# A change to a kernel

A Trainium2 kernel in raw Bass. Each change is traced through the code before it is run; then its result is given, and at the end why.

## The inputs

From the reference program:

~~~python
D_MODEL = 1024
BATCH = 1
SEQ = 512
DEPTH = 2
GRID_W = 64
Q_BLOCK = 128
HEAD_DIM = 64
EPS = 1e-6
A_HEADS = 8
A_KV_HEADS = 2
A_GROUP = A_HEADS // A_KV_HEADS
A_WIDTH = A_HEADS * HEAD_DIM
A_KV_WIDTH = A_KV_HEADS * HEAD_DIM
ROPE_THETA = 10000.0
B_WIDTH = D_MODEL // 2
B_GROUPS = 8
CONV_WIDTH = 31
EVEN_IN = A_WIDTH + 2 * A_KV_WIDTH + 2 * B_WIDTH
EVEN_MIX = A_WIDTH + B_WIDTH
C_HEADS = 8
C_HEAD_DIM = D_MODEL // (2 * C_HEADS)
C_WIDTH = 2 * C_HEADS * C_HEAD_DIM
ODD_IN = 3 * C_WIDTH
REL_BUCKETS = 32
REL_MAX_DIST = 128
MOE_GROUPS = 4
MOE_PER_GROUP = 8
MOE_EXPERTS = MOE_GROUPS * MOE_PER_GROUP
MOE_TOPK = 2
MOE_HIDDEN = 512
MOE_BLOCK = 128
N_EVEN = (DEPTH + 1) // 2
N_ODD = DEPTH // 2
kernel_name = 'hybrid_gqa_conformer_diffattn_hmoe_encoder'
_drawn_inputs = setup_inputs
def setup_inputs(seed: int = 0) -> dict:
    key = jax.random.key(seed)
    ks = jax.random.split(key, 32)
    f32 = jnp.float32
    def nrm(k, shape, scale):
        return jax.random.normal(k, shape, f32) * scale
    def gain(k, shape):
        return 1.0 + 0.02 * jax.random.normal(k, shape, f32)
    D = D_MODEL
    return {
        'x': jax.random.normal(ks[0], (BATCH, SEQ, D), f32),
        'norm_mix': gain(ks[1], (DEPTH, D)),
        'norm_ffn': gain(ks[2], (DEPTH, D)),
        'norm_final': gain(ks[3], (D,)),
        'ev_w_in': nrm(ks[4], (N_EVEN, D, EVEN_IN), D ** -0.5),
        'ev_q_norm': gain(ks[5], (N_EVEN, HEAD_DIM)),
        'ev_k_norm': gain(ks[6], (N_EVEN, HEAD_DIM)),
        'ev_conv_w': nrm(ks[7], (N_EVEN, CONV_WIDTH, B_WIDTH), CONV_WIDTH ** -0.5),
        'ev_conv_b': nrm(ks[8], (N_EVEN, B_WIDTH), 0.02),
        'ev_gn_g': gain(ks[9], (N_EVEN, B_WIDTH)),
        'ev_gn_b': nrm(ks[10], (N_EVEN, B_WIDTH), 0.02),
        'ev_w_out': nrm(ks[11], (N_EVEN, EVEN_MIX, D), EVEN_MIX ** -0.5),
        'od_w_in': nrm(ks[12], (N_ODD, D, ODD_IN), D ** -0.5),
        'od_lam_q1': nrm(ks[13], (N_ODD, C_HEAD_DIM), 0.1),
        'od_lam_k1': nrm(ks[14], (N_ODD, C_HEAD_DIM), 0.1),
        'od_lam_q2': nrm(ks[15], (N_ODD, C_HEAD_DIM), 0.1),
        'od_lam_k2': nrm(ks[16], (N_ODD, C_HEAD_DIM), 0.1),
        'od_subln': gain(ks[17], (N_ODD, 2 * C_HEAD_DIM)),
        'od_w_out': nrm(ks[18], (N_ODD, C_WIDTH, D), C_WIDTH ** -0.5),
        'rel_bias': nrm(ks[19], (REL_BUCKETS, C_HEADS), 0.5),
        'moe_w_group': nrm(ks[20], (DEPTH, D, MOE_GROUPS), D ** -0.5),
        'moe_b_group': nrm(ks[21], (DEPTH, MOE_GROUPS), 0.01),
        'moe_w_expert': nrm(ks[22], (DEPTH, D, MOE_EXPERTS), D ** -0.5),
        'moe_b_expert': nrm(ks[23], (DEPTH, MOE_EXPERTS), 0.01),
        'moe_w1': nrm(ks[24], (DEPTH, MOE_EXPERTS, D, MOE_HIDDEN), D ** -0.5),
        'moe_w3': nrm(ks[25], (DEPTH, MOE_EXPERTS, D, MOE_HIDDEN), D ** -0.5),
        'moe_w2': nrm(ks[26], (DEPTH, MOE_EXPERTS, MOE_HIDDEN, D), MOE_HIDDEN ** -0.5),
    }
def setup_inputs(seed=0):
    import zlib
    import numpy as np
    out = dict(_drawn_inputs(seed))
    spreads = {}
    factors = {'norm_final': 9.07,
     'ev_q_norm': 5.047,
     'ev_k_norm': 4.614,
     'moe_b_group': 15.189,
     'od_subln': 3.725,
     'moe_b_expert': 2.721}
    for name, (base, spread) in spreads.items():
        noise = np.random.default_rng([zlib.crc32(name.encode()), seed]).standard_normal(out[name].shape)
        drawn = base * np.exp(spread * noise) if base else spread * noise
        out[name] = __import__('jax').numpy.asarray(drawn.astype(out[name].dtype))
    for name, factor in factors.items():
        out[name] = (out[name] * factor).astype(out[name].dtype)
    return out
~~~

## The kernel

This version passes the check below. Parts that the changes do not touch are left out, as marked.

~~~python
import math
P = 128
T, D = 512, 1024
TT, KD = T // P, D // P
DEPTH = 2
HD = 64
A_HEADS, A_KV = 8, 2
A_HEADS_PER_KV = A_HEADS // A_KV
CONV_W = 31
C_HEADS = 8
NG, NPG, NE = 4, 8, 32
# ... lines 12 to 18 stand in the diff
NB_L0, NB_L1 = 6, 8
REL = 1024
RB_W = T + 3 * P
# ... lines 22 to 28 stand in the diff
C_W = _at
P_COLS = {}
_at = 0
for _n, _w in (("nmix", 2 * KD), ("nffn", 2 * KD), ("qn", HD), ("kn", HD), ("convw", 4 * CONV_W), ("convb", 4),
               ("gng", 4), ("gnb", 4), ("subln", 1), ("lam", 4 * HD), ("relb", 8),
               ("wr", 2 * KD * (NG + NE)), ("br", 2 * (NG + NE))):
    P_COLS[_n] = (_at, _w)
    _at += _w
P_W = _at
def build(nc, x, consts, params, bucket, norm_final, ev_w_in, ev_w_out, od_w_in, od_w_out, w1, w3, w2, out):
    import concourse.bass as bass
# ... lines 40 to 43 left out
    ALU, ACT, AX = mybir.AluOpType, mybir.ActivationFunctionType, mybir.AxisListType.X
    ctx = ExitStack()
    with ctx:
# ... lines 47 to 51 left out
            def take(self, name, shape, dt=F32):
                n = size_of[dt]
                for s in shape[1:]:
                    n *= s
                n = (n + 31) // 32 * 32
                t = nc.alloc_sbuf_tensor_at(name, shape, dt, offset=self.at)
                self.at += n
                assert self.at <= self.end, name
                return t
        KB = 1024
# ... lines 62 to 69 left out
        X = keep.take("X", [P, TT, D])
# ... lines 71 to 75 left out
        def cst(name):
            a, w = C_COLS[name]
            return CT[:, a:a + w]
        def par(name):
            a, w = P_COLS[name]
            return PR[:, a:a + w]
        rows = Region(rows_at, 16 * KB)
        HN = rows.take("HN", [P, TT, D])
        PT = Region(rows_at, 16 * KB).take("PT", [P, 2, TT, T])
        PT0 = Region(rows_at, 16 * KB).take("PT0", [P, 2, 2, TT, P])
        ropetmp = Region(rows_at, 16 * KB).take("ropetmp", [P, TT, 640])
        mw = Region(rows_at, 16 * KB)
# ... lines 88 to 98 stand in the diff
            W13.append(ring.take(f"w13_{s}", [P, 2, KD, FH]))
            W2.append(ring.take(f"w2_{s}", [P, FK, D]))
        hTf = Region(ring_at + 128 * KB, 16 * KB).take("hTf", [P, KD, T])
        YG = Region(ring_at + 96 * KB, 32 * KB).take("YG", [P, 2 * TT, D])
        gfin = Region(ring_at, 4 * KB).take("gfin", [P, D])
        m0 = Region(ring_at + 32 * KB, 112 * KB)
        hi0, lo0 = m0.take("hi0", [P, KD, T], F32R), m0.take("lo0", [P, KD, T], F32R)
# ... lines 106 to 109 left out
        sg0 = m0.take("sg0", [P, 4, T])
        hpad = m0.take("hpad", [P, 4, T + CONV_W - 1])
        kvT = sg0[:, 0:2, :]
        Wd = Region(ring_at, 16 * KB).take("Wd", [P, 4, CONV_W, 32])
        qT0 = m0.take("qT0", [P, 4, T])
        zeros = m0.take("zeros", [P, T])
        kT0 = m0.take("kT0", [P, A_KV, T])
# ... lines 117 to 119 left out
        hi1, lo1 = m1.take("hi1", [P, KD, T], F32R), m1.take("lo1", [P, KD, T], F32R)
        qT1 = m1.take("qT1", [P, 8, T])
# ... lines 122 to 137 left out
        slotsel = tl.take("slotsel", [P, 8, SLOT])
# ... lines 139 to 148 left out
        logT = sm.take("logT", [NG + NE, T])
# ... lines 150 to 164 left out
        keep2 = Region(keep.at, keep.end - keep.at)
        cbf = keep2.take("cbf", [P, 3, P], BF16)
        rk = keep2.take("rk", [P, 6, 8])
        wgt = keep2.take("wgt", [P, TT, 2])
        sloti = keep2.take("sloti", [P, 8], U32)
        idxI = keep2.take("idxI", [SLOT, NBLK + 1], U32)
        icol = keep2.take("icol", [SLOT, 1], U32)
# ... lines 172 to 180 stand in the diff
        y_dram = [nc.dram_tensor(f"y_dram{l}", (NBLK * SLOT, D), F32, kind="Internal").ap() for l in range(DEPTH)]
        line_dram = nc.dram_tensor("line_dram", (8, REL), F32, kind="Internal").ap()
        def sem(name):
            return ctx.enter_context(nc.semaphore(name))
        s_const, s_bkt, s_gfin = sem("s_const"), sem("s_bkt"), sem("s_gfin")
        s_x = [sem(f"s_x_{t}") for t in range(TT)]
        s_line_mm, s_line, s_line_st = sem("s_line_mm"), sem("s_line"), sem("s_line_st")
# ... lines 188 to 217 left out
        s_hnst, s_lgps, s_lgT, s_lgtr, s_rt, s_M, s_gexp, s_rank, s_cnt, s_nb, s_bst, s_sel, s_idx, s_tabs = (
            sem(n) for n in ("s_hnst", "s_lgps", "s_lgT", "s_lgtr", "s_rt", "s_M", "s_gexp", "s_rank", "s_cnt", "s_nb", "s_bst",
                             "s_sel", "s_idx", "s_tabs"))
        s_w13 = [[sem(f"s_w13_{l}_{s}") for s in range(RING)] for l in range(DEPTH)]
        s_w2 = [[sem(f"s_w2_{l}_{s}") for s in range(RING)] for l in range(DEPTH)]
        s_icol, s_xg, s_xtr, s_xT, s_g1, s_sg, s_h, s_htr, s_hT, s_g2, s_yev, s_yst = (
            sems2(n) for n in ("s_icol", "s_xg", "s_xtr", "s_xT", "s_g1", "s_sg", "s_h", "s_htr", "s_hT", "s_g2", "s_yev", "s_yst"))
# ... lines 225 to 252 left out
        def split_hi(act, G, k):
# ... lines 254 to 263 left out
            act.activation(chunked(whi[:, u % 4, 0:w], G, False), chunked(raw[:, c % 2, k % 4, 0:w], G, True), ACT.Copy).then_inc(s_uhi, 1)
# ... lines 265 to 273 left out
        def dense(pe, G, hi, lo, after=None, chunk=None):
# ... lines 275 to 279 left out
            for k in range(KD):
# ... lines 281 to 284 left out
                for a in range(n_banks):
                    b = bank_of(G, a)[:, :]
                    t = slice(a * P, a * P + P)
                    for n, (wp, xp) in enumerate(((whi, hi), (wlo, hi), (whi, lo))):
# ... lines 289 to 292 left out
                        last = pe.matmul(b, lhsT, rhs, start=(k == 0 and n == 0), stop=(k == KD - 1 and n == 2))
                    if k == KD - 1:
                        last.then_inc(s_gdone, 4 // n_banks)
                if k < KD - 1:
                    last.then_inc(s_used, 1)
# ... lines 298 to 302 left out
        def bcast(ap, n):
            return ap.unsqueeze(2).broadcast_to([ap.shape[0], ap.shape[1], n])
# ... lines 305 to 309 left out
        def _(sp):
# ... lines 311 to 322 left out
            def load_w2(l, s, e):
                src = slice(e, e + 1) if isinstance(e, int) else bass.ds(e, 1)
                sp.dma_start(W2[s][:, :, :].rearrange("p (c a) d -> p c (a d)", c=2),
                             w2[l, src].rearrange("e (c p a) d -> p (e c) (a d)", c=2, a=2)).then_inc(s_w2[l][s], 16)
            for l in range(DEPTH):
# ... lines 328 to 336 left out
                else:
                    tot = sp.snap(sp.value_load(blkI[0:1, NE:NE + 1], min_val=NE, max_val=NBLK))
                    sp.wait_ge(s_g2[0], tot)
# ... lines 340 to 363 left out
                if l == 0:
                    load_w2(0, 1, 1)
                sp.wait_ge(s_lgps, l + 1)
                sp.wait_ge(s_xg[l], 16)
                load_w2(l, 2, 2)
                sp.wait_ge(s_bst, 2 * l + 2)
# ... lines 370 to 376 stand in the diff
                with sp.Fori(1, NE // RING) as i:
                    for s in range(RING):
                        refill(s, sp.snap(i * RING + s))
                for e in range(NE // RING * RING, NE):
                    refill(e % RING, e)
            tot = sp.snap(sp.value_load(blkI[0:1, NE:NE + 1], min_val=NE, max_val=NBLK))
            sp.wait_ge(s_g2[1], tot)
            sp.dma_start(gfin[:, :], norm_final.rearrange("(a d) -> a d", a=1).broadcast_to([P, D])).then_inc(s_gfin, 16)
            sp.wait_ge(s_out, 16 * TT)
        @block.tensor
        def _(pe):
            ident = cst("ident")
            pe.wait_ge(s_const, 32)
            def transposes(i, after=None):
                for k in range(KD):
                    for t in range(TT):
                        if k == 0:
                            pe.wait_ge(s_hn, TT * i + t + 1)
                        last = pe.transpose(B[k][:, t * P:t * P + P], HN[:, t, k * P:k * P + P], ident)
                    last.then_inc(s_htps, 1)
                    if after and k in after:
                        after[k]()
            def mixer0():
# ... lines 400 to 405 left out
                def kv_transposes():
                    pe.wait_ge(s_line, 2)
                    for j in range(2):
                        pe.wait_ge(s_kvT, j + 1)
                        for t in range(TT):
                            last = pe.transpose(B[6 + j][:, t * P:t * P + P], kvT[:, j, t * P:t * P + P], ident)
                        last.then_inc(s_kvtr, 1)
# ... lines 413 to 417 left out
                for w in range(CONV_W):
                    for i in range(4):
                        for j in range(4):
                            last = pe.matmul(B[i][32 * j:32 * j + 32, :], Wd[32 * i:32 * i + 32, j, w, :], hpad[32 * i:32 * i + 32, j, w:w + T],
                                             start=w == 0, stop=w == CONV_W - 1)
                last.then_inc(s_convd, 1)
                def qk_transposes(chunk, bank):
                    for t in range(TT):
                        last = pe.transpose(bank[:, t * P:t * P + P], zqk[:, t, chunk * P:chunk * P + P], ident)
                    last.then_inc(s_qktr, 1)
# ... lines 428 to 430 left out
                for c in range(4):
                    pe.wait_ge(s_cev, c + 1)
                    pe.matmul(B[c][:, :], cst("blk64"), sg0[:, c, :], start=True, stop=True).then_inc(s_gmean, 1)
                N = A_HEADS // 2 * TT
                def scores(n):
                    j, qt = n // TT, n % TT
                    for o in range(2):
                        rows_ = slice(o * HD, o * HD + HD)
                        last = pe.matmul(B[4 + 2 * (n % 2) + o][:, :], qT0[rows_, j, qt * P:qt * P + P],
                                         kT0[rows_, 2 * j // A_HEADS_PER_KV, :], start=True, stop=True)
                    last.then_inc(s_s[0], 1)
# ... lines 442 to 446 left out
                for c in range(4):
                    pe.wait_ge(s_gsq, c + 1)
                    pe.matmul(B[c][:, :], cst("blk64"), P0[:, c // 2, c % 2, :], start=True, stop=True).then_inc(s_gvar, 1)
                pe.wait_ge(s_qT, 4)
                for n in range(1, N + 3):
# ... lines 452 to 456 left out
                    if 0 <= m < N:
                        for o in range(2):
# ... lines 459 to 463 left out
                            for kt in range(TT):
                                last = pe.transpose(B[o][:, kt * P:kt * P + P], P0[:, m % 2, o, kt * P:kt * P + P], ident)
                            last.then_inc(s_tr[0], 1)
                    m = n - 3
                    if m >= 0:
# ... lines 469 to 473 left out
                        for kt in range(TT):
                            for o in range(2):
                                last = pe.matmul(B[2 + j % 2][o * HD:o * HD + HD, qt * P:qt * P + P], v0[:, kt, kv * HD:kv * HD + HD],
                                                 PT0[:, m % 2, o, kt, :], start=kt == 0, stop=kt == TT - 1)
                        last.then_inc(s_o[0], 1)
# ... lines 479 to 481 left out
            def mixer1():
# ... lines 483 to 488 left out
                def head_output(h, kts):
                    for kt in kts:
# ... lines 491 to 494 left out
                        last = pe.matmul(B[6][:, :], v1[:, kt, h * P:h * P + P], PT[:, h % 2, kt, :],
                                         start=kt == 0, stop=kt == TT - 1)
                    if kt == TT - 1:
                        last.then_inc(s_o[1], 1)
                def mean_squares(h):
# ... lines 500 to 502 left out
                    pe.matmul(B[7][:, :], cst("mean128"), osq[:, :], start=True, stop=True).then_inc(s_ms, 1)
                N = C_HEADS * TT
                for n in range(N + 4):
# ... lines 506 to 515 left out
                    if 0 <= m < N:
# ... lines 517 to 519 left out
                        for kt in range(TT):
                            last = pe.transpose(B[4 + m % 2][:, kt * P:kt * P + P], Am[:, m % 2, kt * P:kt * P + P], ident)
                        last.then_inc(s_tr[1], 1)
# ... lines 523 to 530 left out
            def router(l):
# ... lines 532 to 539 left out
                for t in range(TT):
                    last = pe.transpose(B[1][:, t * 64:t * 64 + NG + NE], logT[:, t * P:t * P + P], ident[0:NG + NE, 0:NG + NE])
                last.then_inc(s_lgtr, 1)
                pe.wait_ge(s_M, l + 1)
                pe.wait_ge(s_cbf, 3)
                for t in range(TT):
                    for u in range(t + 1):
                        last = pe.matmul(B[2][:, t * NE:t * NE + NE], cbf[:, 0 if u == t else 1, :], Mb[:, u, :],
                                         start=u == 0, stop=u == t)
                last.then_inc(s_rank, 1)
                for t in range(TT):
                    last = pe.matmul(B[3][0:NE, 0:1], Mb[:, t, :], cbf[:, 1, 0:1], start=t == 0, stop=t == TT - 1)
                last.then_inc(s_cnt, 1)
                pe.wait_ge(s_nb, l + 1)
                pe.matmul(B[4][:, 0:NE + 1], nbb[:, :], cbf[0:NE, 2, 0:NE + 1], start=True, stop=True).then_inc(s_cnt, 1)
                pe.wait_ge(s_sel, l + 1)
                for j in range(8):
                    last = pe.matmul(B[5][0:SLOT, 0:NBLK + 1], slotsel[:, j, :], blksel[:, j, :], start=j == 0, stop=j == 7)
                last.then_inc(s_idx, 1)
            def experts(l):
                pe.wait_ge(s_tabs, l + 1)
                def row_transposes():
                    pe.transpose(B[0][:, 0:P], xg2[:, 0:P], ident)
# ... lines 563 to 572 stand in the diff
                    b1 = pe.snap(pe.value_load(blkI[0:1, at(e + 1)], min_val=1, max_val=NBLK))
# ... lines 574 to 598 stand in the diff
                with pe.Fori(0, NE // RING) as i:
                    use = pe.snap(i + 1)
                    for s in range(RING):
                        expert(pe.snap(i * RING + s), s, use)
                for e in range(NE // RING * RING, NE):
                    expert(e, e % RING, e // RING + 1)
            for l in range(DEPTH):
# ... lines 606 to 609 left out
        def _(act):
            def rms(i, ready):
                if i:
                    act.activation(tabw[:, 0:1], cst("eps6"), ACT.Ln)
# ... lines 614 to 619 left out
                act.activation(stats[:, 4:8], stats[:, 0:4], ACT.Ln, scale=1.0 / D, bias=cst("eps6")).then_inc(s_sq, 1)
# ... lines 621 to 638 left out
            def mixer0():
# ... lines 640 to 642 left out
                for j in range(2):
                    act.wait_ge(s_line_mm, j + 1)
                    act.activation(line[:, j * 512:j * 512 + 512], B[6 + j][0:8, :], ACT.Copy).then_inc(s_line, 1)
# ... lines 646 to 648 left out
                def kv():
                    for a in range(2):
                        act.wait_ge(s_gdone, 4 + 2 * a + 2)
                        act.activation(kvT[:, a, :], B[4 + a][:, :], ACT.Copy).then_inc(s_kvT, 1)
# ... lines 653 to 656 left out
                def head_rstd():
                    act.wait_ge(s_zss, 1)
                    act.activation(ssq[:, :], ssq[:, :], ACT.Ln, scale=1.0 / HD, bias=cst("eps6")).then_inc(s_zsq, 1)
# ... lines 660 to 666 left out
                def queries(j, bank):
                    act.wait_ge(s_qktr, j + 2)
                    act.activation(qT0[:, j, :], bank[:, :], ACT.Copy).then_inc(s_qT, 1)
# ... lines 670 to 675 left out
                for c in range(4):
                    act.wait_ge(s_gvar, c + 1)
                    act.activation(hpad[:, c, 0:T], B[c][:, :], ACT.Ln, bias=cst("eps5")).then_inc(s_grs, 1)
                for c in range(4):
                    act.wait_ge(s_grs, c + 1)
                    act.activation(hpad[:, c, 0:T], hpad[:, c, 0:T], ACT.Exp, scale=-0.5).then_inc(s_gnr, 1)
                N = A_HEADS // 2 * TT
                for n in range(N + 3):
# ... lines 684 to 692 left out
                    if 0 <= m < N:
                        for o in range(2):
# ... lines 695 to 697 left out
                            act.activation(PT0[:, m % 2, o, :, :], B[o][:, :].rearrange("p (k q) -> p k q", k=TT), ACT.Copy).then_inc(s_pt[0], 1)
                    if n >= 6 and n % 4 == 2:
                        j = (n - 6) // 4
                        act.wait_ge(s_o[0], 4 * j + 4)
                        act.activation(hi0[:, j, :], B[2 + j % 2][:, :], ACT.Copy).then_inc(s_cathi[0], 1)
# ... lines 703 to 706 left out
                for c in range(4):
                    act.wait_ge(s_gy, c + 1)
                    act.activation(hi0[:, 4 + c, :], hpad[:, c, 0:T], ACT.Copy).then_inc(s_cathi[0], 1)
                splits(4, ks=range(4, KD))
                splits(5)
            def mixer1():
# ... lines 713 to 729 left out
                for n in range(N + 12):
                    if n >= 11 and n % TT == 3 and n < N + 8:
# ... lines 732 to 735 left out
                        act.activation(osb[:, h % 3, :], B[6][:, :], ACT.Copy).then_inc(s_osb, 1)
# ... lines 737 to 742 left out
                    if 0 <= m < N:
# ... lines 744 to 747 left out
                        act.activation(PT[:, h % 2, :, qt * P:qt * P + P], B[4 + m % 2][:, :].rearrange("p (k q) -> p k q", k=TT),
                                       ACT.Copy).then_inc(s_pt[1], 1)
# ... lines 750 to 757 left out
                    if n >= 13 and n % TT == 1:
# ... lines 759 to 762 left out
                        act.activation(msum[:, h % 2, :], B[7][:, :], ACT.Copy).then_inc(s_ors, 1)
                        if h % 2:
                            act.wait_ge(s_ors, h + 1)
                            act.activation(msum[:, :, :], msum[:, :, :], ACT.Ln, bias=cst("eps5")).then_inc(s_oln, 1)
                            act.wait_ge(s_oln, h // 2 + 1)
                            act.activation(msum[:, :, :], msum[:, :, :], ACT.Exp, scale=-0.5).then_inc(s_orms, 1)
                    if n >= 19 and n % (2 * TT) == 3:
                        for h in range((n - 19) // TT, (n - 19) // TT + 2):
                            act.wait_ge(s_on, h + 1)
                            act.activation(hi1[:, h, :], osb[:, h % 3, :], ACT.Copy, scale=lamt[:, 7:8]).then_inc(s_cathi[1], 1)
                splits(12, ks=range(4, KD))
                splits(13)
            def router(l):
# ... lines 776 to 778 left out
                for k in range(1, KD, 2):
                    act.wait_ge(s_htps, KD * i + k + 1)
                    act.activation(hTf[:, k, :], B[k][:, :], ACT.Copy, scale=par("nffn")[:, l * KD + k:l * KD + k + 1]).then_inc(s_hfa, 1)
                act.wait_ge(s_lgps, l + 1)
                act.activation(logT[:, :], B[0][0:NG + NE, :], ACT.Copy).then_inc(s_lgT, 1)
                act.wait_ge(s_rt, 2 * l + 1)
                act.activation(r4[:, 8:12, :].rearrange("p a b -> p (a b)"), g8[:, :, 0:4], ACT.Exp).then_inc(s_gexp, 1)
                act.wait_ge(s_rt, 2 * l + 2)
                act.activation(r4[:, 5, :], r4[:, 4, :], ACT.Exp).then_inc(s_gexp, 1)
            def experts(l):
                act.wait_ge(s_bst, 2 * l + 2)
                tot = act.snap(act.value_load(blkI[0:1, NE:NE + 1], min_val=NE, max_val=NBLK))
                act.activation(r4[:, 11, :], r4[:, 4, :], ACT.Copy).then_inc(s_yev[l], 1)
# ... lines 792 to 811 stand in the diff
                experts(l)
            rms(4, lambda t: (s_mo[1], 2 * (t + 1)))
            for t in range(TT):
                act.wait_ge(s_hn, 4 * TT + t + 1)
                act.dma_start(out[0, t * P:t * P + P, :], HN[:, t, :]).then_inc(s_out, 16)
        @block.vector
        def _(dve):
            dve.wait_ge(s_const, 32)
            lp = par("lam").rearrange("p (j d) -> p j d", j=4)
            for j in range(2):
                dve.tensor_tensor_reduce(out=(ssum, rsum)[j][:, :], in0=lp[:, 2 * j, :], in1=lp[:, 2 * j + 1, :], scale=1.0, scalar=0.0,
                                         op0=ALU.mult, op1=ALU.add, accum_out=lamt[:, j:j + 1]).then_inc(s_lam, 1)
            for j, name in enumerate(("tri", "ones", "triexp")):
                w = C_COLS[name][1]
                dve.tensor_copy(cbf[:, j, 0:w], cst(name)).then_inc(s_cbf, 1)
            def normalise(i):
                dve.wait_ge(s_rstd, i + 1)
                for t in range(TT):
# ... lines 830 to 833 left out
                    dve.tensor_scalar(dst, src, stats[:, 8 + t:9 + t], None, ALU.mult).then_inc(s_hn, 1)
            def mixer_input(i, l, hi, lo):
                for k in range(KD):
                    dve.wait_ge(s_hi, KD * (i // 2) + k + 1)
                    dve.scalar_tensor_tensor(out=lo[:, k, :], in0=B[k][:, :], scalar=par("nmix")[:, l * KD + k:l * KD + k + 1],
                                             in1=hi[:, k, :].bitcast(F32), op0=ALU.mult, op1=ALU.subtract).then_inc(s_lo, 1)
# ... lines 840 to 857 left out
            def mixer0():
# ... lines 859 to 864 left out
                dve.tensor_scalar(lamt[:, 5:6], lamt[:, 4:5], LAM_INIT, None, ALU.add).then_inc(s_lam, 1)
                dve.tensor_scalar(lamt[:, 7:8], par("subln"), 1.0 - LAM_INIT, None, ALU.mult).then_inc(s_lam, 1)
# ... lines 867 to 871 left out
                def head_squares():
                    dve.wait_ge(s_zsq, 1)
                    dve.tensor_reduce(ssq[:, :], ropetmp[:, :, :].rearrange("p t (h d) -> p (t h) d", d=HD), AX, ALU.add).then_inc(s_zss, 1)
                def head_scale():
                    dve.wait_ge(s_zrs, 1)
                    z3 = zqk[:, :, :].rearrange("p t (h d) -> p (t h) d", d=HD)
                    dve.tensor_tensor(z3, z3, bcast(ssq[:, :], HD), ALU.mult).then_inc(s_zn, 1)
# ... lines 879 to 884 left out
                for t in range(TT):
                    for j, (a, n) in enumerate(((0, A_HEADS), (A_HEADS, A_KV))):
                        v = rope_in[:, t, a:a + n, :]
                        g = gc[:, j, t, :].unsqueeze(1).broadcast_to([P, n, HD])
                        dve.tensor_tensor(v, v, g, ALU.mult).then_inc(s_zn, 1)
                dve.wait_ge(s_zn, 9)
                dve.tensor_tensor(zqk[:, :, :], zqk[:, :, :], ropetmp[:, :, :], ALU.add).then_inc(s_rope, 1)
# ... lines 892 to 900 left out
                def normalise_p(m):
                    for i in (2 * m, 2 * m + 1):
# ... lines 903 to 905 left out
                        dve.tensor_scalar(P0[:, m % 2, i % 2, :], P0[:, m % 2, i % 2, :], rsum[:, i:i + 1], None, ALU.mult).then_inc(s_pn[0], 1)
# ... lines 907 to 909 left out
                for n in range(N):
                    dve.wait_ge(s_s[0], n + 1)
                    dve.tensor_reduce(mx[:, 2 * n:2 * n + 2], BB[:, 4 + 2 * (n % 2):6 + 2 * (n % 2), :], AX, ALU.max).then_inc(s_mx[0], 1)
                    dve.wait_ge(s_mx[0], n + 1)
                    dve.tensor_scalar(nmx[:, 2 * n:2 * n + 2], mx[:, 2 * n:2 * n + 2], -HD ** -0.5, None, ALU.mult).then_inc(s_nmx[0], 1)
                    if n >= 1:
                        normalise_p(n - 1)
                    if 2 <= n < 6:
                        c = n - 2
                        dve.wait_ge(s_gnr, 4)
                        dve.tensor_tensor(sg0[:, c, :], sg0[:, c, :], hpad[:, c, 0:T], ALU.mult).then_inc(s_gnr, 1)
# ... lines 921 to 925 left out
                for c in range(4):
                    dve.wait_ge(s_cathi[0], 4 + c + 1)
                    dve.tensor_tensor(lo0[:, 4 + c, :], hpad[:, c, 0:T], hi0[:, 4 + c, :].bitcast(F32), ALU.subtract).then_inc(s_cat[0], 1)
# ... lines 929 to 932 left out
            def mixer1():
# ... lines 934 to 943 left out
                def difference(m):
# ... lines 945 to 953 left out
                    dve.scalar_tensor_tensor(out=Am[:, m % 2, :], in0=Pm[:, m % 2, 0, :], scalar=rsum[:, i:i + 1],
                                             in1=Pm[:, m % 2, 1, :], op0=ALU.mult, op1=ALU.subtract).then_inc(s_pn[1], 1)
                def head_norm(h):
                    dve.wait_ge(s_orms, h // 2 + 1)
                    dve.tensor_tensor(osb[:, h % 3, :], osb[:, h % 3, :], msum[:, h % 2, :], ALU.mult).then_inc(s_on, 1)
                def head_lo(h):
                    dve.wait_ge(s_cathi[1], h + 1)
                    dve.scalar_tensor_tensor(out=lo1[:, h, :], in0=osb[:, h % 3, :], scalar=lamt[:, 7:8], in1=hi1[:, h, :].bitcast(F32),
                                             op0=ALU.mult, op1=ALU.subtract).then_inc(s_cat[1], 1)
# ... lines 963 to 969 left out
                for n in range(N):
# ... lines 971 to 983 left out
                    dve.tensor_scalar(nmx[:, 2 * n:2 * n + 2], mx[:, 2 * n:2 * n + 2], -1.0, None, ALU.mult).then_inc(s_nmx[1], 1)
# ... lines 985 to 996 left out
            def router(l):
# ... lines 998 to 1009 left out
                def link(ins):
                    step[0] += 1
                    ins.then_inc(s_v, 1)
                    dve.wait_ge(s_v, step[0])
# ... lines 1014 to 1027 left out
                it = cst("iota")
# ... lines 1029 to 1034 left out
                for t in range(TT):
                    (link if t == TT - 1 else count)(dve.max(em[:, t, :], elg[:, t, :]))
                for t in range(TT):
                    (link if t == TT - 1 else count)(dve.max_index(ei[:, t, :], em[:, t, :], elg[:, t, :]))
                link(dve.tensor_copy(eid[:, :, :], ei[:, :, 0:2]))
                dve.tensor_tensor(r4[:, 4, :], em[:, :, 1], em[:, :, 0], ALU.subtract).then_inc(s_rt, 1)
                link(dve.scalar_tensor_tensor(out=eid[:, :, :], in0=bcast(gf, 2), scalar=float(NPG), in1=eid[:, :, :],
                                              op0=ALU.mult, op1=ALU.add))
                for j in range(2):
                    (link if j else count)(dve.tensor_tensor(OH[:, :, j, :], it[:, 0:NE].unsqueeze(1).broadcast_to([P, TT, NE]),
                                           bcast(eid[:, :, j], NE), ALU.is_equal))
                dve.tensor_tensor(Mb[:, :, :], OH[:, :, 0, :], OH[:, :, 1, :], ALU.add).then_inc(s_M, 1)
                dve.wait_ge(s_gexp, 2 * l + 1)
                link(dve.tensor_reduce(r4[:, 1, :], r4[:, 8:12, :].rearrange("p a b -> p (a b)").rearrange("p (t g) -> p t g", t=TT), AX, ALU.add))
                link(dve.reciprocal(r4[:, 2, :], r4[:, 1, :]))
                dve.wait_ge(s_gexp, 2 * l + 2)
                link(dve.tensor_scalar(r4[:, 6, :], r4[:, 5, :], 1.0, None, ALU.add))
                link(dve.reciprocal(r4[:, 7, :], r4[:, 6, :]))
                link(dve.tensor_tensor(wgt[:, :, 0], r4[:, 7, :], r4[:, 2, :], ALU.mult))
                link(dve.tensor_tensor(wgt[:, :, 1], wgt[:, :, 0], r4[:, 5, :], ALU.mult))
                dve.wait_ge(s_rank, l + 1)
                rp = B[2][:, 0:TT * NE].rearrange("p (t e) -> p t e", t=TT)
                for j in range(2):
                    (link if j else count)(dve.tensor_tensor(pk[:, :, j, :], OH[:, :, j, :], rp, ALU.mult))
# ... lines 1059 to 1073 stand in the diff
                link(dve.tensor_reduce(rk[:, 2, :], pk[:, :, :, :].rearrange("p t j e -> p (t j) e"), AX, ALU.add))
                link(dve.tensor_tensor(rk[:, 3, :], rk[:, 2, :], rk[:, 1, :], ALU.add))
                link(dve.scalar_tensor_tensor(out=rk[:, 4, :], in0=rk[:, 1, :], scalar=-float(SLOT), in1=rk[:, 0, :],
                                              op0=ALU.mult, op1=ALU.add))
# ... lines 1078 to 1084 stand in the diff
                    if t < TT - 1:
                        count(last)
                last.then_inc(s_sel, 1)
# ... lines 1088 to 1111 stand in the diff
                for t in range(TT):
                    for j in range(2):
                        dve.wait_ge(s_yg[2 * t + j], 16 * (l + 1))
                        if j:
                            dve.wait_ge(s_mo[l], 2 * t + 1)
                        dve.scalar_tensor_tensor(out=X[:, t, :], in0=YG[:, 2 * t + j, :], scalar=wgt[:, t, j:j + 1], in1=X[:, t, :],
                                                 op0=ALU.mult, op1=ALU.add).then_inc(s_mo[l], 1)
# ... lines 1119 to 1125 left out
            for t in range(TT):
                dve.scalar_tensor_tensor(out=HN[:, t, :], in0=X[:, t, :], scalar=stats[:, 8 + t:9 + t], in1=gfin[:, :],
                                         op0=ALU.mult, op1=ALU.mult).then_inc(s_hn, 1)
        @block.gpsimd
        def _(pool):
# ... lines 1131 to 1133 left out
            for j, g in enumerate(("qn", "kn")):
                pool.tensor_tensor(gc[:, j, :, :], cst("ropec").rearrange("p (t d) -> p t d", t=TT),
                                   par(g).unsqueeze(1).broadcast_to([P, TT, HD]), ALU.mult).then_inc(s_tab, 1)
# ... lines 1137 to 1139 left out
                for o in range(2):
                    pool.tensor_tensor(ov[:, :, :, o, :], sv[:, :, :, o, :], gv[:, :, 1 - o, :].unsqueeze(1).broadcast_to([P, TT, 2, 16]),
                                       ALU.mult).then_inc(s_tab2, 1)
            pool.tensor_tensor(Wd[:, :, :, :].rearrange("p j w c -> p (j w) c"), bcast(par("convw"), 32),
                               cst("dia32").unsqueeze(1).broadcast_to([P, 4 * CONV_W, 32]), ALU.mult).then_inc(s_wd, 1)
            pool.wait_ge(s_zn, 1)
            pool.wait_ge(s_tab2, 4)
            for t in range(TT):
                for j, (a, n) in enumerate(((0, A_HEADS), (A_HEADS, A_KV))):
# ... lines 1149 to 1151 left out
                    for o in range(2):
                        last = pool.tensor_tensor(dst[:, :, :, o, :], src[:, :, :, 1 - o, :],
                                                  tab[:, :, o, :].unsqueeze(1).broadcast_to([P, n, 2, 16]), ALU.mult)
            last.then_inc(s_r2, 1)
            pool.wait_ge(s_zero0, 2)
            for l in range(DEPTH):
                pool.dma_start(y_dram[l][NE * SLOT:NBLK * SLOT, :].rearrange("(p a) (h n) -> p (a h) n", p=P, n=T),
                               zeros[:, :].unsqueeze(1).broadcast_to([P, (NBLK - NE) * SLOT // P * D // T, T])).then_inc(s_y0, 16)
            def experts(l):
# ... lines 1161 to 1163 left out
                tot = pool.snap(pool.value_load(blkI[0:1, NE:NE + 1], min_val=NE, max_val=NBLK))
                pool.wait_ge(s_hnst, 16 * l + 16)
                more = pool.snap(tot + 1)
                with pool.Fori(0, more) as b:
                    pool.wait_ge(s_xT[l], b + 1)
                    pool.tensor_copy(icol[:, :], idxI[:, bass.ds(b, 1)]).then_inc(s_icol[l], 1)
                    pool.wait_ge(s_hnst, 16 * l + 16)
                    pool.wait_ge(s_icol[l], b + 1)
                    pool.indirect_dma_start(out=xg2[0:SLOT, :], out_offset=None, in_=hn_dram[l],
                                            in_offset=bass.IndirectOffsetOnAxis(ap=icol[:, :], axis=0)).then_inc(s_xg[l], 16)
                pool.wait_ge(s_yst[l], 32 * tot + 1)
                pool.tensor_tensor(passed[:, :], CT[:, 0:1], CT[:, 0:1], ALU.mult).then_inc(s_all, 1)
                pool.wait_ge(s_all, l + 1)
                pool.wait_ge(s_y0, 32)
                for j in range(2 * TT):
                    pool.indirect_dma_start(out=YG[:, j, :], out_offset=None, in_=y_dram[l],
                                            in_offset=bass.IndirectOffsetOnAxis(ap=sloti[:, j:j + 1], axis=0)).then_inc(s_yg[j], 16)
            experts(0)
            pool.wait_ge(s_rstd, 3)
            pool.memset(kz1[:, :, :, :], 0.0).then_inc(s_kzz, 1)
            pool.wait_ge(s_gfree[0], 4 * 4)
# ... lines 1185 to 1192 left out
def shape_constants():
    import numpy as np
    c = np.zeros((P, C_W), np.float32)
    def put(name, value):
        a, w = C_COLS[name]
        c[:, a:a + w] = value
    p = np.arange(P)
    put("ident", np.eye(P))
    put("blk64", (p[:, None] // 64 == p[None, :] // 64) / 64.0)
    put("mean128", 1.0 / P)
# ... lines 1203 to 1210 stand in the diff
    put("eps5", 1e-5)
    tok = np.arange(T)
    inv = 10000.0 ** (-np.arange(16) / 16.0)
    ang = np.concatenate([np.tile((tok // 64)[:, None] * inv, 2), np.tile((tok % 64)[:, None] * inv, 2)], axis=1)
    sign = np.tile(np.repeat([-1.0, 1.0], 16), 2)
    put("ropec", np.cos(ang).reshape(TT, P, HD).transpose(1, 0, 2).reshape(P, -1))
    put("ropes", (np.sin(ang) * sign).reshape(TT, P, HD).transpose(1, 0, 2).reshape(P, -1))
    rel = np.arange(REL) - (T - 1)
    n = np.abs(rel)
    f = np.float32
    large = 8 + (np.log(np.maximum(n, 1).astype(f) / f(8)) / f(math.log(128 / 8)) * f(8)).astype(np.int32)
    bucket = np.where(rel > 0, 16, 0) + np.where(n < 8, n, np.minimum(large, 15))
    onehot = (np.arange(32)[:, None] == bucket[None, :]).astype(np.float32)
    return c, np.ascontiguousarray(onehot[:, ::-1])
def pack_params(d):
    import numpy as np
    pr = np.zeros((P, P_W), np.float32)
    def put(name, value, rows=P):
        a, w = P_COLS[name]
        pr[:rows, a:a + w] = value
    put("nmix", d["norm_mix"].reshape(2, KD, P).transpose(2, 0, 1).reshape(P, -1))
    put("nffn", d["norm_ffn"].reshape(2, P, KD).transpose(1, 0, 2).reshape(P, -1))
    put("qn", d["ev_q_norm"][0][None])
# ... lines 1234 to 1261 left out
~~~

## The check

Each version is built for the chip and then run in the instruction-level simulator with its race detector on. The run must end, and the outputs must be finite and agree with the reference within bounds. A version can fail by a data race, a semaphore race, a deadlock, NaN or inf, wrong values, a read of memory that it has not written, or a refusal by the build. The simulator fills memory that was never written with NaN and refuses most reads of bytes that still belong to an earlier tile. The race detector takes semaphore waits and drains, with what follows from them, as order. Queue order serves between TensorE's matmuls and transposes, except in the row-tile case below; on another engine it does not order a compute instruction's write after an earlier compute instruction's read, whatever the distance. It also counts as data races, when nothing orders them, two engines on one PSUM bank and 32-partition quadrant, reads included; two matmuls from different row tiles of one tiling mode into one bank and quadrant; and two Pool instructions in which different Q7 cores both read or both write the same 16 partitions, the cores being counted from each operand's start partition. A wait on an engine's compute instruction covers its earlier compute instructions. Most reads of SBUF or PSUM bytes last written under another tensor's name are refused, padding included.

## Change 1, to the kernel above

~~~diff
--- before.py
+++ after.py
@@ -12,7 +12,8 @@
 FH = 512
 FK = FH // P
 HH = FH // 2
-SLOT = 64
+SLOT = 32
+NTHR = T // SLOT - 1
 NBLK = NE + 2 * T // SLOT
 RING = 3
 LAM_INIT = 0.8 - 0.6 * math.exp(-0.3 * 1)
@@ -22,7 +23,7 @@
 C_COLS = {}
 _at = 0
 for _n, _w in (("ident", P), ("blk64", P), ("mean128", P), ("tri", P), ("ones", P), ("triexp", NE + 1),
-               ("thr", 7), ("iota", SLOT), ("dia32", 32), ("tok", TT), ("eps6", 1), ("eps5", 1),
+               ("thr", NTHR), ("iota", NBLK + 1), ("dia32", 32), ("tok", TT), ("eps6", 1), ("eps5", 1),
                ("ropec", TT * HD), ("ropes", TT * HD)):
     C_COLS[_n] = (_at, _w)
     _at += _w
@@ -88,11 +89,11 @@
         xg2 = mw.take("xg2", [P, D])
         xg = xg2[0:SLOT, :]
         xT = mw.take("xT", [P, KD, SLOT])
-        hh2 = mw.take("hh2", [P, FH])
-        hh = hh2[0:SLOT, :]
-        sgate = mw.take("sgate", [P, FH])
-        hT = mw.take("hT", [P, FK, SLOT])
-        ysb = mw.take("ysb", [P, 512])
+        hh2 = mw.take("hh2", [P, HH])
+        hh = hh2[0:2 * SLOT, :]
+        sgate = mw.take("sgate", [P, HH])
+        hT = mw.take("hT", [P, 2, 2, SLOT])
+        ysb = mw.take("ysb", [P, 256])
         ring = Region(ring_at, 144 * KB)
         W13, W2 = [], []
         for s in range(RING):
@@ -172,9 +173,9 @@
         passed = keep2.take("passed", [P, 1])
         blkf = keep2.take("blkf", [P, NE + 1])
         blkI = keep2.take("blkI", [1, NE + 1], I32)
-        nbk = keep2.take("nbk", [NE, 16])
+        nbk = keep2.take("nbk", [NE, NTHR + 3])
         nbb = keep2.take("nbb", [NE, P], BF16)
-        thrm = keep2.take("thrm", [P, 8, 7])
+        thrm = keep2.take("thrm", [P, 8, NTHR])
         BB = ctx.enter_context(nc.psum_tensor("bank", [P, 8, 512], F32))
         B = [BB[:, i, :] for i in range(8)]
         hn_dram = [nc.dram_tensor(f"hn_dram{l}", (T, D), F32, kind="Internal").ap() for l in range(DEPTH)]
@@ -370,7 +371,7 @@
                 def refill(s, e):
                     done = sp.snap(sp.value_load(blkI[0:1, slice(e - 2, e - 1) if isinstance(e, int) else bass.ds(e - 2, 1)],
                                                  min_val=1, max_val=NBLK))
-                    sp.wait_ge(s_g1[l], done * 2)
+                    sp.wait_ge(s_g1[l], done)
                     load_w13(l, s, e)
                     sp.wait_ge(s_g2[l], done)
                     load_w2(l, s, e)
@@ -563,10 +564,9 @@
                     for k in range(1, KD):
                         last = pe.transpose(B[0][:, k * SLOT:k * SLOT + SLOT], xg[:, k * P:k * P + P], ident[0:SLOT, 0:SLOT])
                     return last
-                def hidden_transposes(c):
-                    bank = B[(2, 5)[c]]
-                    pe.transpose(bank[:, 0:P], hh2[:, 2 * c * P:2 * c * P + P], ident)
-                    return pe.transpose(bank[:, SLOT:2 * SLOT], hh[:, (2 * c + 1) * P:(2 * c + 2) * P], ident[0:SLOT, 0:SLOT])
+                def hidden_transposes():
+                    pe.transpose(B[2][:, 0:P], hh2[:, 0:P], ident)
+                    return pe.transpose(B[2][:, 2 * SLOT:4 * SLOT], hh[:, P:2 * P], ident[0:2 * SLOT, 0:2 * SLOT])
                 def expert(e, s, use):
                     at = (lambda v: slice(v, v + 1)) if isinstance(e, int) else (lambda v: bass.ds(v, 1))
                     b0 = pe.snap(pe.value_load(blkI[0:1, at(e)], min_val=0, max_val=NBLK))
@@ -574,25 +574,24 @@
                     with pe.Fori(b0, b1) as b:
                         pe.wait_ge(s_w13[l][s], 32 * use)
                         pe.wait_ge(s_xT[l], b + 2)
-                        for c in range(2):
-                            for k in range(KD):
-                                for j in range(2):
-                                    last = pe.matmul(B[(1, 4)[c]][j * SLOT:j * SLOT + SLOT, 0:HH], xT[:, k, :],
+                        for k in range(KD):
+                            for j in range(2):
+                                for c in range(2):
+                                    q = 2 * j + c
+                                    last = pe.matmul(B[1][q * SLOT:q * SLOT + SLOT, 0:HH], xT[:, k, :],
                                                      W13[s][:, j, k, c * HH:c * HH + HH], start=k == 0, stop=k == KD - 1)
-                            last.then_inc(s_g1[l], 1)
-                        for c in range(2):
-                            pe.wait_ge(s_h[l], 2 * b + c + 1)
-                            hidden_transposes(c).then_inc(s_htr[l], 1)
-                            if c == 0:
-                                pe.wait_ge(s_xg[l], 16 * b + 32)
-                                row_transposes().then_inc(s_xtr[l], 1)
-                                pe.wait_ge(s_w2[l][s], 16 * use)
-                                pe.wait_ge(s_yev[l], b + 1)
-                            pe.wait_ge(s_hT[l], 2 * b + c + 1)
-                            for k in range(2 * c, 2 * c + 2):
-                                for j in range(2):
-                                    last = pe.matmul(B[3][j * SLOT:j * SLOT + SLOT, :], hT[:, k, :], W2[s][:, k, j * 512:j * 512 + 512],
-                                                     start=k == 0, stop=k == FK - 1)
+                        last.then_inc(s_g1[l], 1)
+                        pe.wait_ge(s_xg[l], 16 * b + 32)
+                        row_transposes().then_inc(s_xtr[l], 1)
+                        pe.wait_ge(s_h[l], b + 1)
+                        hidden_transposes().then_inc(s_htr[l], 1)
+                        pe.wait_ge(s_w2[l][s], 16 * use)
+                        pe.wait_ge(s_yev[l], b + 1)
+                        pe.wait_ge(s_hT[l], b + 1)
+                        for k in range(FK):
+                            for m in range(4):
+                                last = pe.matmul(B[3][m * SLOT:m * SLOT + SLOT, 0:256], hT[:, k % 2, k // 2, :], W2[s][:, k, m * 256:m * 256 + 256],
+                                                 start=k == 0, stop=k == FK - 1)
                         last.then_inc(s_g2[l], 1)
                 pe.wait_ge(s_xg[l], 16)
                 row_transposes().then_inc(s_xtr[l], 1)
@@ -792,20 +791,17 @@
                 act.activation(r4[:, 10, :], r4[:, 4, :], ACT.Copy).then_inc(s_yst[l], 1)
                 y = y_dram[l].rearrange("(b s) d -> b s d", s=SLOT)
                 with act.Fori(0, tot) as b:
-                    for c in range(2):
-                        act.wait_ge(s_g1[l], 2 * b + c + 1)
-                        act.activation(sgate[SLOT:P, c * HH:c * HH + HH], B[(1, 4)[c]][0:SLOT, 0:HH], ACT.Silu).then_inc(s_sg[l], 1)
-                    for c in range(2):
-                        act.wait_ge(s_htr[l], 2 * b + c + 1)
-                        act.activation(hT[:, 2 * c:2 * c + 2, :].rearrange("p k s -> p (k s)"), B[(2, 5)[c]][:, 0:2 * SLOT], ACT.Copy
-                                       ).then_inc(s_hT[l], 1)
+                    act.wait_ge(s_g1[l], b + 1)
+                    act.activation(sgate[2 * SLOT:P, :], B[1][0:2 * SLOT, 0:HH], ACT.Silu).then_inc(s_sg[l], 1)
+                    act.wait_ge(s_htr[l], b + 1)
+                    act.activation(hT[:, :, :, :].rearrange("p a c s -> p (a c s)"), B[2][:, 0:4 * SLOT], ACT.Copy).then_inc(s_hT[l], 1)
                     act.wait_ge(s_g2[l], b + 1)
-                    act.wait_ge(s_yst[l], 32 * b + 1)
-                    act.activation(ysb[:, :], B[3][:, :], ACT.Copy).then_inc(s_yev[l], 1)
+                    act.wait_ge(s_yst[l], 64 * b + 1)
+                    act.activation(ysb[:, :], B[3][:, 0:256], ACT.Copy).then_inc(s_yev[l], 1)
                     act.wait_ge(s_yev[l], b + 2)
-                    for j in range(2):
-                        act.dma_start(y[bass.ds(b, 1), :, j * 512:j * 512 + 512].rearrange("b s n -> (b s) n"),
-                                      ysb[j * SLOT:j * SLOT + SLOT, :]).then_inc(s_yst[l], 16)
+                    for m in range(4):
+                        act.dma_start(y[bass.ds(b, 1), :, m * 256:m * 256 + 256].rearrange("b s n -> (b s) n"),
+                                      ysb[m * SLOT:m * SLOT + SLOT, :]).then_inc(s_yst[l], 16)
             for l in range(DEPTH):
                 (mixer0, mixer1)[l]()
                 router(l)
@@ -1059,15 +1055,15 @@
                 link(dve.tensor_reduce(rk[:, 0, :], pk[:, :, :, :].rearrange("p t j e -> p (t j) e"), AX, ALU.add))
                 dve.wait_ge(s_cnt, 2 * l + 1)
                 link(dve.tensor_copy(nbk[:, 0:1], B[3][0:NE, 0:1]))
-                link(dve.tensor_tensor(nbk[:, 1:8], nbk[:, 0:1].broadcast_to([NE, 7]), cst("thr")[0:NE, :], ALU.is_gt))
-                link(dve.tensor_reduce(nbk[:, 8:9], nbk[:, 1:8], AX, ALU.add))
-                link(dve.tensor_scalar(nbk[:, 9:10], nbk[:, 8:9], 1.0, None, ALU.add))
-                dve.tensor_copy(nbb[:, :], nbk[:, 9:10].broadcast_to([NE, P])).then_inc(s_nb, 1)
+                link(dve.tensor_tensor(nbk[:, 1:1 + NTHR], nbk[:, 0:1].broadcast_to([NE, NTHR]), cst("thr")[0:NE, :], ALU.is_gt))
+                link(dve.tensor_reduce(nbk[:, NTHR + 1:NTHR + 2], nbk[:, 1:1 + NTHR], AX, ALU.add))
+                link(dve.tensor_scalar(nbk[:, NTHR + 2:NTHR + 3], nbk[:, NTHR + 1:NTHR + 2], 1.0, None, ALU.add))
+                dve.tensor_copy(nbb[:, :], nbk[:, NTHR + 2:NTHR + 3].broadcast_to([NE, P])).then_inc(s_nb, 1)
                 dve.wait_ge(s_cnt, 2 * l + 2)
                 dve.tensor_copy(blkI[:, :], B[4][0:1, 0:NE + 1]).then_inc(s_bst, 1)
                 dve.tensor_copy(blkf[:, :], B[4][:, 0:NE + 1]).then_inc(s_bst, 1)
                 dve.wait_ge(s_bst, 2 * l + 2)
-                link(dve.tensor_tensor(thrm[:, :, :], bcast(rk[:, 0, :], 7), cst("thr").unsqueeze(1).broadcast_to([P, 8, 7]), ALU.is_ge))
+                link(dve.tensor_tensor(thrm[:, :, :], bcast(rk[:, 0, :], NTHR), cst("thr").unsqueeze(1).broadcast_to([P, 8, NTHR]), ALU.is_ge))
                 link(dve.tensor_reduce(rk[:, 1, :], thrm[:, :, :], AX, ALU.add))
                 bs = blkf[:, 0:NE].unsqueeze(1).broadcast_to([P, 8, NE])
                 link(dve.tensor_tensor(pk[:, :, :, :].rearrange("p t j e -> p (t j) e"), OH[:, :, :, :].rearrange("p t j e -> p (t j) e"), bs, ALU.mult))
@@ -1078,7 +1074,7 @@
                 link(dve.scalar_tensor_tensor(out=rk[:, 5, :], in0=rk[:, 3, :], scalar=float(SLOT), in1=rk[:, 4, :],
                                               op0=ALU.mult, op1=ALU.add))
                 link(dve.tensor_copy(sloti[:, :], rk[:, 5, :]))
-                dve.tensor_tensor(slotsel[:, :, :], it.unsqueeze(1).broadcast_to([P, 8, SLOT]), bcast(rk[:, 4, :], SLOT), ALU.is_equal)
+                dve.tensor_tensor(slotsel[:, :, :], it[:, 0:SLOT].unsqueeze(1).broadcast_to([P, 8, SLOT]), bcast(rk[:, 4, :], SLOT), ALU.is_equal)
                 link(dve.tensor_tensor(blksel[:, :, :], it[:, 0:NBLK + 1].unsqueeze(1).broadcast_to([P, 8, NBLK + 1]), bcast(rk[:, 3, :], NBLK + 1), ALU.is_equal))
                 for t in range(TT):
                     last = dve.tensor_scalar(blksel[:, 2 * t:2 * t + 2, :], blksel[:, 2 * t:2 * t + 2, :], cst("tok")[:, t:t + 1], None, ALU.mult)
@@ -1088,24 +1084,21 @@
                 dve.wait_ge(s_idx, l + 1)
                 dve.tensor_copy(idxI[:, :], B[5][0:SLOT, 0:NBLK + 1]).then_inc(s_tabs, 1)
                 dve.wait_ge(s_hnst, 16 * l + 16)
-                link(dve.memset(xg2[SLOT:P, 0:P], 0.0))
-                link(dve.memset(hh2[SLOT:P, 0:P], 0.0))
-                link(dve.memset(hh2[SLOT:P, 2 * P:3 * P], 0.0))
+                link(dve.memset(xg2[SLOT:2 * SLOT, 0:P], 0.0))
+                link(dve.memset(xg2[2 * SLOT:P, 0:P], 0.0))
+                link(dve.memset(hh2[2 * SLOT:P, 0:P], 0.0))
                 dve.memset(r4[:, 3, :], 0.0).then_inc(s_xT[l], 1)
             def experts(l):
                 tot = dve.snap(dve.value_load(blkI[0:1, NE:NE + 1], min_val=NE, max_val=NBLK))
                 gain = bcast(par("nffn")[:, l * KD:l * KD + KD], SLOT)
                 def rows():
-                    dve.tensor_tensor(xT[:, :, :], B[0][:, :].rearrange("p (k s) -> p k s", k=KD), gain, ALU.mult).then_inc(s_xT[l], 1)
+                    dve.tensor_tensor(xT[:, :, :], B[0][:, 0:KD * SLOT].rearrange("p (k s) -> p k s", k=KD), gain, ALU.mult).then_inc(s_xT[l], 1)
                 dve.wait_ge(s_xtr[l], 1)
                 rows()
                 with dve.Fori(0, tot) as b:
-                    for c in range(2):
-                        dve.wait_ge(s_sg[l], 2 * b + c + 1)
-                        dve.tensor_tensor(hh[:, c * HH:c * HH + HH].rearrange("q (a p) -> q a p", a=2),
-                                          B[(1, 4)[c]][SLOT:P, 0:HH].rearrange("q (p a) -> q a p", a=2),
-                                          sgate[SLOT:P, c * HH:c * HH + HH].rearrange("q (p a) -> q a p", a=2), ALU.mult
-                                          ).then_inc(s_h[l], 1)
+                    dve.wait_ge(s_sg[l], b + 1)
+                    dve.tensor_tensor(hh[:, :].rearrange("q (a p) -> q a p", a=2), B[1][2 * SLOT:P, 0:HH].rearrange("q (p a) -> q a p", a=2),
+                                      sgate[2 * SLOT:P, :].rearrange("q (p a) -> q a p", a=2), ALU.mult).then_inc(s_h[l], 1)
                     dve.wait_ge(s_xtr[l], b + 2)
                     rows()
             def combine(l):
@@ -1203,8 +1196,8 @@
     put("tri", p[:, None] < p[None, :])
     put("ones", 1.0)
     put("triexp", p[:, None] < np.arange(NE + 1)[None, :])
-    put("thr", SLOT * (1.0 + np.arange(7)))
-    put("iota", np.arange(SLOT))
+    put("thr", SLOT * (1.0 + np.arange(NTHR)))
+    put("iota", np.arange(NBLK + 1))
     put("dia32", p[:, None] % 32 == np.arange(32)[None, :])
     put("tok", p[:, None] + P * np.arange(TT)[None, :])
     put("eps6", 1e-6)
~~~

### Trace

1. The hunks, in order.
 - Constants: `SLOT` 64 to 32, new `NTHR` = 512/32 - 1 = 15. `NBLK` goes from 48 to 32 + 1024/32 = 64.
 - Columns: `thr` 7 to 15, `iota` 64 to `NBLK + 1` = 65.
 - `mw` tiles: `hh2`, `sgate` [P,256], `hT` [P,2,2,32], `ysb` [P,256], `xT` [P,8,32].
 - `nbk` 18 wide, `thrm` [P,8,15].
 - SP `refill`: wait on `s_g1` becomes `done`.
 - PE: `hidden_transposes` into bank 2 only; the expert body uses bank 1 (four column tiles), bank 2, and bank 3 (four column tiles). `s_g1`, `s_h`, `s_htr`, `s_hT` now count one per block.
 - ACT: one Silu, one `hT` copy, one `ysb` copy, four stores; `s_yst` wait `64 * b + 1`.
 - DVE: router widths, memsets, `rows`, a single gate product.
 - `shape_constants`: the two tables.

2. Widths. A count of at most 512 is compared with 32, 64, ..., 480. For 512, 15 thresholds are exceeded, plus 1 gives 16 blocks, and 16 * 32 = 512 rows. `iota` has 65 entries; `blksel` uses 65 and `slotsel` uses `it[:, 0:SLOT]`. `nbk` uses column 0, columns 1..15, column 16 and column 17, so 18 fits. Closed.

3. Space. `mw` holds 4096 + 1024 + 1024 + 1024 + 512 + 1024 = 8704 bytes of 16 KiB. `slotsel` shrinks by 1024 bytes. `idxI` grows by 64 bytes padded, `thrm` by 256, `nbk` by 32, and the constants by 36. `keep` cannot be totalled because its lines are left out; the growth is small.

4. First matmul. `B[1][q * SLOT:q * SLOT + SLOT, 0:HH]` with q = 2j + c starts at 0, 32, 64, 96 and contracts 128 rows. Does `start` for q = 1 wipe q = 0? The Trainium skill's PSUM page makes the zero region bank by 32-partition quadrant, and each q owns one quadrant. Gate (j = 0) fills partitions 0..63 and up (j = 1) fills 64..127. The Silu reads 0..63 into `sgate[64:128]`; the product reads bank 1 at 64 and `sgate` at 64, so both inputs start in one quadrant, with only one from PSUM. Closed.

5. Hidden layout. `hh[c*32+s, a*128+p]` holds hidden unit c*256 + 2p + a. The first transpose puts a = 0 in columns 0..127, with 64..127 coming from the rows of `hh2` zeroed by `dve.memset(hh2[2 * SLOT:P, 0:P], 0.0)`. The second overwrites columns 64..127 with a = 1. Column a*64 + c*32 + s is exactly `hT[:, a, c, s]`. `W2` index k is 2c + a from `"e (c p a) d -> p (e c) (a d)"`, and `hT[:, k % 2, k // 2, :]` agrees with it. Closed.

6. Row transposes. The full transpose of `xg2[:, 0:P]` needs partitions 32..127 of columns 0..127. The two memsets cover 32..63 and 64..127. Columns 32..127 of bank 0 are then overwritten by k = 1, 2, 3 with K = 32. All start at row 0, and the 128-row tile shares that row group. `rows` reads `B[0][:, 0:256]`, all written. Closed.

7. Loop order on PE. At b = 0 PE waits `s_xT` 2 (memset 1, first `rows` 2), then issues 64 matmuls, `s_g1` 1, waits `s_xg` 32, transposes block 1, and waits `s_h` 1. The gather of block 1 needs only `s_xT` >= 2, so there is no cycle. At a middle trip b = 20 the values are `s_xT` 22, `s_xg` 352, `s_h` 21. At the last trip b = tot - 1 it needs gather number tot, which Pool issues because `more` is tot + 1. Closed.

8. Reuse of buffers.
 - Bank 1 is rewritten after PE waited `s_h` b+1, which follows `s_sg` b+1, so both readers are done.
 - Bank 2 is rewritten after `s_hT` b+1.
 - `hT` is rewritten after `s_htr` b+2, issued behind the block-b matmuls.
 - Bank 3 waits `s_yev` b+1, which is the previous evacuation.
 - `xT` is rewritten after `s_xtr` b+2, behind the `s_g1` matmuls.
 - `refill` counts one `s_g1` per block, matching `done`.

 All closed.

9. `s_yst`. ACT's dummy gives 1. Each block now makes four stores of `.then_inc(s_yst[l], 16)`, so 64 per block, and ACT's own wait is `64 * b + 1`. The final value is 64*tot + 1. Who else waits on it? Pool does: `pool.wait_ge(s_yst[l], 32 * tot + 1)`. No hunk touches that line. Two stores per block used to make it the last value; now it is half way.

10. Does something else hold Pool back? With tot = 48 the wait asks for 1537, met when 24 blocks are stored, while the last value is 3073. Pool's loop ends at b = 48 with `s_xT` >= 49, meaning `rows` for block 47 is done; that happens during block 46 on DVE. The stores of blocks 46 and 47 need `s_g2` 47 and 48, which come later. After the wait stand the `passed` product, `s_all` (Pool's own), and `s_y0` >= 32 (the zero fill). None follows the stores.

11. So `pool.indirect_dma_start(out=YG[:, j, :], ..., in_=y_dram[l], ...)` reads `y_dram[l]` while ACT's DMAs still write the final blocks into it. The Trainium skill's DMA page says that only the completion semaphore orders a DMA that reads what another writes. Because tot is at least 32, this holds on every routing, in layer 0 already.

12. Could another class come first? For odd tot, 32*tot + 1 falls in the middle of a block, for example tot = 47: 1505 = 64*23 + 33, where any two of four concurrent stores can meet it. That would be a semaphore race, dependent on parity. `YG` also overlays slot 2's `W13`, but expert 29's last block is at most tot - 3, finished before Pool's `s_xT` >= tot + 1. Stale rows would be finite from block 32 up, where the zero fill lies, and so give wrong values behind the race.

13. Weighing. The compute rewrite is consistent. The certain fault is the unaltered Pool wait of `32 * tot + 1` against 64 per block, which leaves the gathers of `y_dram` unordered with the last stores. A semaphore race is possible for odd tot, and wrong values would follow. The forecast is a data race on DRAM.

Verdict before the run: it fails with a data race (chance of passing: 3 in 100).

### Result

The version failed with a data race.

~~~text
RaceCondition: Single-core race (core 0)
READ(y_dram0) without proper synchronization with prior op WRITE(y_dram0) that updates s_yst_0 to 2705, but this READ only waited on s_yst_0 >= 2689. Both are SDMA packets (numbered per (queue, engine) ring, over the whole run, in the order their producers registered them): prior is packets on HWDGE queue of Activation (qActDynamicHW) engines 0,1,2,3,4,5,6,7,8,9,10,11,12,13,14,15 (#168 on engine 0); current is packet #49 on SWDGE queue 0 (qPoolDynamic) engine 8: different DMA queues, and nothing but a waited semaphore orders packets across queues. Remedy: wait the earlier DMA's semaphore befor [cut]
Prior Instruction I-5112 : ACT DMACopy out=[dt.float32@y_dram0_set:R[Activation_tmp_5110][[1024, 32], [1, 256]], R64[Activation_bcreg1_lo:Activation_bcreg1_hi]] in=[dt.float32@ysb_64_set:[[256, 32], [1, 256]], R64[Activation_bcreg1_lo:Activation_bcreg1_hi]] queue=qActDynamicHW mode=Copy oob_is_err=True cce_op=AluOpType.bypass single_packet=False ant_dge_precooked=True  update:S[s_yst_0]+=16
Current Instruction I-7291 :  PL DMACopy out=[dt.float32@YG_72_set:[[8192, 128], [1, 1024]]] in=[dt.float32@y_dram0_set:[[1024, 2048], [1, 1024]], dt.uint32@sloti_132_set:[[8, 128], [1, 1]], R[Pool_last_index_7289]] queue=qPoolDynamic mode=Copy oob_is_err=True cce_op=AluOpType.bypass single_packet=False ant_dge_precooked=False  update:S[s_yg_0]+=16
~~~

## Trying a fix

Steps 9 to 11 found this. With `tot` 45, the READ's 2689, 64 * 42 + 1, is ACT's own wait reaching Pool through `s_sg` and `s_xT`; 2705 is block 42's first store. Pool's own wait asks only 1441. The repair must count 64 per block.

~~~diff
--- before.py
+++ after.py
@@ -1165,5 +1165,5 @@
                     pool.indirect_dma_start(out=xg2[0:SLOT, :], out_offset=None, in_=hn_dram[l],
                                             in_offset=bass.IndirectOffsetOnAxis(ap=icol[:, :], axis=0)).then_inc(s_xg[l], 16)
-                pool.wait_ge(s_yst[l], 32 * tot + 1)
+                pool.wait_ge(s_yst[l], 64 * tot + 1)
                 pool.tensor_tensor(passed[:, :], CT[:, 0:1], CT[:, 0:1], ALU.mult).then_inc(s_all, 1)
                 pool.wait_ge(s_all, l + 1)
~~~

ACT's dummy gives 1 and four stores of 16 give 64 per block, so `64 * tot + 1` is the last value in either layer: reachable, never mid-block, and after every store into `y_dram`. No printed wait leads from the gathers back to those stores, so no cycle arises. Combine, layer 1 and the final numbers have not run yet; the layouts and counts traced agree, which leaves a small risk. Chance of passing: 93 in 100.

The patched version passed the check.

The run confirms that the full count closes the race and that layer 1, combine and the numbers hold; the patched version was not run on a chip. The patch cures the fault: the gathers now follow every store, and it gives up only their unsafe overlap with the last stores. "With `tot` 45" is inferred from the counts, not printed. No other printed line needs mending.

## Why change 1 failed

Before the change, two stores of 16 gave 32 per block, so Pool's unaltered wait named the final value and covered every store. The deciding rule is in the Trainium skill's DMA page: only a waited completion semaphore orders one DMA's read after another's write. By that page a chip can also gather stale rows; not run.

The trace in hindsight. Steps 9 to 11 decided it, by the right cause.

Step 7, "then issues 64 matmuls", is false: 8 k by 2 j by 2 c is 32.

Step 10 names only "the stores of blocks 46 and 47". Block 45's stores are also unordered for tot = 48, and the reported pair is of that kind: block tot - 3.

Step 12, for tot = 47, "where any two of four concurrent stores can meet it" is false as a hazard. Pool's earlier `s_xT` wait already implies `s_yst` >= 64*44 + 1 = 2817, above 1505. Step 13's "A semaphore race is possible for odd tot" is false for the same reason. The patched version waits for the full count anyway.

The keep total in step 3 stayed open on left-out lines; the build that reached the simulator settles it.

To carry over. When a change alters how much is added to a semaphore, by DMAs or by compute instructions, recompute every wait on that semaphore on all engines, including waits in lines the diff leaves alone.
